# A change to a kernel

A Trainium2 kernel in raw Bass. Each change is traced through the code before it is run; then its result is given, and at the end why.

## The inputs

From the reference program:

~~~python
D_MODEL = 1024
BATCH = 1
SEQ = 2048
DEPTH = 2
DEC_BATCH = 8
DEC_SEQ = 4
PAST_LEN = 4096
PAGE_SIZE = 128
N_MIXERS = 2
N_A = (DEPTH + 1) // 2
N_B = DEPTH // 2
D_PLE = 256
EPS = 1e-6
D_RNN = D_MODEL
N_LRU_BLOCKS = 8
LRU_BLOCK = D_RNN // N_LRU_BLOCKS
CONV_W = 4
LRU_C = 8.0
HEAD_DIM = 64
N_HEADS = D_MODEL // HEAD_DIM
N_KV = N_HEADS // 4
GROUP = N_HEADS // N_KV
Q_W = N_HEADS * HEAD_DIM
KV_W = N_KV * HEAD_DIM
D_ATT = Q_W
WINDOW = 128
BLOCK = 128
ALIBI_MAX = 8.0
NEG_INF = -1e30
kernel_name = 'hybrid_rglru_swa_sink_decoder_step'
_drawn_inputs = setup_inputs
def setup_inputs(seed: int = 0) -> dict:
    key = jax.random.key(seed)
    ks = jax.random.split(key, 26)
    def nrm(k, shape, scale):
        return jax.random.normal(k, shape, jnp.float32) * scale
    a0 = jax.random.uniform(ks[20], (N_A, D_RNN), jnp.float32, 0.9, 0.999)
    s0 = a0 ** (1.0 / LRU_C)
    return {
        'x_prompt': nrm(ks[0], (BATCH, SEQ, D_MODEL), 1.0),
        'x_sample': nrm(ks[1], (DEC_BATCH, DEC_SEQ, D_MODEL), 1.0),
        'p_prompt': nrm(ks[2], (DEPTH, BATCH, SEQ, D_PLE), 1.0),
        'p_sample': nrm(ks[3], (DEPTH, DEC_BATCH, DEC_SEQ, D_PLE), 1.0),
        'state_lru_h': nrm(ks[4], (N_A, DEC_BATCH, D_RNN), 0.5),
        'state_conv': nrm(ks[5], (N_A, DEC_BATCH, CONV_W - 1, D_RNN), 1.0),
        'cache_k': nrm(ks[6], (N_B, DEC_BATCH, WINDOW, N_KV, HEAD_DIM), 1.0),
        'cache_v': nrm(ks[7], (N_B, DEC_BATCH, WINDOW, N_KV, HEAD_DIM), 1.0),
        'norm_g': 1.0 + nrm(ks[8], (DEPTH, D_MODEL), 0.02),
        'final_norm_g': 1.0 + nrm(ks[9], (D_MODEL,), 0.02),
        'ple_norm_g': 1.0 + nrm(ks[10], (DEPTH, D_MODEL), 0.02),
        'w_ple_gate': nrm(ks[11], (DEPTH, D_MODEL, D_MODEL), D_MODEL ** -0.5),
        'w_ple_proj': nrm(ks[12], (DEPTH, D_PLE, D_MODEL), D_PLE ** -0.5),
        'w_in_a': nrm(ks[13], (N_A, D_MODEL, 2 * D_RNN), D_MODEL ** -0.5),
        'conv_w_a': nrm(ks[14], (N_A, CONV_W, D_RNN), CONV_W ** -0.5),
        'conv_b_a': nrm(ks[15], (N_A, D_RNN), 0.01),
        'w_rgate': nrm(ks[16], (N_A, N_LRU_BLOCKS, LRU_BLOCK, LRU_BLOCK), LRU_BLOCK ** -0.5),
        'b_rgate': nrm(ks[17], (N_A, D_RNN), 0.01),
        'w_igate': nrm(ks[18], (N_A, N_LRU_BLOCKS, LRU_BLOCK, LRU_BLOCK), LRU_BLOCK ** -0.5),
        'b_igate': nrm(ks[19], (N_A, D_RNN), 0.01),
        'lru_lambda': jnp.log(s0) - jnp.log1p(-s0),
        'w_out_a': nrm(ks[21], (N_A, D_RNN, D_MODEL), D_RNN ** -0.5),
        'w_in_b': nrm(ks[22], (N_B, D_MODEL, Q_W + 2 * KV_W + D_ATT), D_MODEL ** -0.5),
        'sinks': nrm(ks[23], (N_B, N_HEADS), 0.5),
        'w_out_b': nrm(ks[24], (N_B, D_ATT, D_MODEL), D_ATT ** -0.5),
    }
def setup_inputs(seed=0):
    import zlib
    import numpy as np
    out = dict(_drawn_inputs(seed))
    spreads = {}
    factors = {'final_norm_g': 8.11, 'ple_norm_g': 29.313, 'b_rgate': 8.0, 'b_igate': 8.0, 'sinks': 7.054}
    for name, (base, spread) in spreads.items():
        noise = np.random.default_rng([zlib.crc32(name.encode()), seed]).standard_normal(out[name].shape)
        drawn = base * np.exp(spread * noise) if base else spread * noise
        out[name] = jnp.asarray(drawn.astype(out[name].dtype))
    for name, factor in factors.items():
        out[name] = (out[name] * factor).astype(out[name].dtype)
    return out
~~~

## The kernel

This version passes the check below. Parts that the changes do not touch are left out, as marked.

~~~python
from contextlib import ExitStack
import concourse.bass as bass
from concourse import mybir
F32 = mybir.dt.float32
F32R = mybir.dt.float32r
ALU = mybir.AluOpType
ACT = mybir.ActivationFunctionType
AX_X = mybir.AxisListType.X
D = 1024
KT = D // 128
SEQ = 2048
GROUPS = 4
TP = SEQ // GROUPS
NSEQ, ST = 8, 4
SG = NSEQ // GROUPS
TS = SG * ST
T = TP + TS
C = T // 2
TB = C - TS
TAPS = 4
PREV = TAPS - 1
SEG = PREV + ST
PAD = 2
FLAT = TP + PAD + SG * SEG
XBW = FLAT + PREV
S0 = TP + PAD
NH, HD, NKV = 16, 64, 4
WIN = 128
BLK = 128
NB = TP // BLK
NU = NB * NKV
SW = WIN + ST
EPS = 1e-6
MASKED = 1e33
ORDER = [("X", 0), ("X", 1), ("X", 2)]
# ... lines 36 to 40 left out
Z0 = len(ORDER)
for _m in range(KT):
    ORDER += [("Z", _m), ("P", _m)]
L1 = len(ORDER)
# ... lines 45 to 51 left out
Z1 = len(ORDER)
for _m in range(KT):
    ORDER += [("z", _m), ("p", _m)]
NBLK = len(ORDER)
AT = {b: c for c, b in enumerate(ORDER)}
RING, STAGE = 4, 2
AHEAD = RING - 1
assert NBLK % RING == 0 and NBLK % STAGE == 0
FILL = (KT - 2) * KT // NU
WHOLE = {max(0, -(-KT * (j - 1) // FILL) - 1): j for j in range(1, KT)}
RI_BEFORE = {2: 0, 3: 1}
RI_BEFORE.update({2 * n: n for n in range(2, KT)})
PAIR = []
# ... lines 65 to 71 left out
def before_in_pair(c):
    return next(p for p in range(c - 1, c - NBLK - 1, -1) if PAIR[p % NBLK] == PAIR[c])
FREE_HEAD = 4
def is_small(c):
    return ORDER[c % NBLK][0] in "Pp"
def slope(head):
    return 2.0 ** (-8.0 * (head + 1) / NH)
V_G0, V_G1, V_P0, V_P1, V_FIN = 0, 8, 16, 24, 32
V_CW, V_CB, V_BR, V_BI, V_LAM, V_SINK, V_SINKS = 40, 72, 80, 88, 96, 104, 120
NVEC = 124
N_IN0, N_FIN, N_PL0, N_IN1, N_PL1 = range(5)
NORMS = 5
DVE_CHAIN, ACT_CHAIN = 129, 8
class Stage:
    def __init__(self, nc, ctx, name, per, head=0, step=1):
        self.sem = ctx.enter_context(nc.semaphore(name))
        self.per, self.head, self.step = per, head, step
    def at(self, g, n):
        if isinstance(g, tuple):
            g, n = g[0], n + g[1] * self.per
        assert (isinstance(g, int) and g) or self.head + n > 0
        return g * (self.per * self.step) + (self.head + n) * self.step
def build(nc, A):
    ctx = ExitStack()
    with ctx:
        base = 16512
        place = [base]
        def sb_at(name, shape, dt, offset):
            return nc.alloc_sbuf_tensor_at(name, [128] + list(shape), dt, offset=offset)
        def sb(name, shape, dt=F32):
            n = 4
            for s in shape:
                n *= s
            off = place[0]
            place[0] += (n + 31) // 32 * 32
            return sb_at(name, shape, dt, off)
        H = sb("resid", [KT, T])
        a_at = place[0]
        Ahi = sb("a_hi", [KT, T], F32R)
        Alo = sb("a_lo", [KT, T], F32R)
        Bhi = sb("b_hi", [KT, T], F32R)
        Blo = sb("b_lo", [KT, T], F32R)
        Q = sb_at("q", [KT, T], F32, a_at)
        LR = sb("lru_or_o", [4, FLAT])
# ... lines 116 to 118 left out
        KS = sb_at("ks", [2, SG, SW], F32, p_at)
        KSX = sb_at("ks_swapped", [2, SG, SW], F32, p_at + 4 * 2 * SG * SW)
        VS = sb_at("vs", [SG, NKV * HD], F32, p_at + 8 * 2 * SG * SW)
        VN = sb_at("vs_new", [SG, NKV * HD], F32, p_at + 8 * 2 * SG * SW + 4 * SG * NKV * HD)
        assert 8 * 2 * SG * SW + 8 * SG * NKV * HD <= 16 * T
        WH = sb("w_hi", [RING, KT, 128], F32R)
        WL = sb("w_lo", [RING, KT, 128], F32R)
        WS = sb("w_stage", [STAGE, KT, 128])
        WRI = sb("w_ri", [2 * KT, 128])
        K = sb("k", [2, BLK + TP])
        KX = sb("k_swapped", [2, BLK + TP])
        V = sb("v", [1 + NB, NKV * HD])
        t_at = place[0]
        XB = sb("conv_in", [2, XBW])
        XC = sb("conv_out", [2, FLAT])
        TR = sb("gate_r", [FLAT])
        AA = sb("decay", [FLAT])
        TH = sb("decay_th", [FLAT])
        TI = sb("gate_i", [FLAT])
        SC = sb_at("scores", [3, 4, 2 * BLK], F32, t_at)
        PT = sb_at("probs_t", [2, 4 * BLK], F32, t_at + 12288)
        VT = sb_at("v_t", [2, T], F32, t_at)
        PS_ = sb_at("p_stage", [2, T], F32, t_at)
        XS = sb_at("x_stage", [2, T], F32, t_at + 8 * T)
        assert 16384 <= place[0] - t_at and 16 * T <= place[0] - t_at
        GH = sb("gate_half", [2, T])
        TG = sb("gate_tanh", [3, T])
        R = sb("inv_rms", [T])
        RN = sb("inv_rms_in0", [T])
        SQ = sb("square", [2, T])
        ACC = sb("square_sum", [T])
        ACCN = sb("square_sum_in0", [T])
        DIST = sb("dist", [2 * BLK])
        DIST0 = sb("dist_first", [2 * BLK])
        TBS = sb("bias_s", [2, SG * SW])
        IDN = sb("identity", [128])
        ONE = sb("ones", [128])
        VEC = sb("vec", [NVEC])
        C1 = sb("lru_c", [2, KT])
        EPT = sb("eps", [1])
        QS = sb("qs", [SG, NKV, 32])
        OS = sb("os", [KT, TS])
        HC = sb("h_carry", [KT])
        HST = sb("h_state", [KT, SG])
        HSO = sb("h_state_out", [KT, SG])
        CC = sb("conv_carry", [KT, PREV])
        CST = sb("conv_state", [KT, SG, PREV])
        CSO = sb("conv_state_out", [KT, SG, PREV])
        MX = sb("row_max", [4, 4])
        NM = sb("row_max_neg", [4, 4])
        ES = sb("sink_exp", [4, 4])
        DEN = sb("row_sum", [4, 4])
        SP = sb("softplus_tmp", [6, KT])
        assert place[0] <= nc.sbuf_usable_end, place[0]
        PSUM = ctx.enter_context(nc.psum_tensor("psum", [128, 8, 512], F32))
        def pair(p):
            return PSUM[:, 2 * p:2 * p + 2, 0:C]
        def halves(ap):
            return ap.rearrange("p (a c) -> p a c", a=2)
        def samples(ap):
            return ap.rearrange("p (s t) -> p s t", t=ST)
        def segments(ap):
            return ap.rearrange("p (s w) -> p s w", w=SEG)
        def stage(name, per, head=0, step=1):
            return Stage(nc, ctx, name, per, head, step)
# ... lines 184 to 204 left out
        lo = {o: stage(o + "_lo", KT) for o in ops}
        p_hi, p_lo = stage("p_hi_done", 2), stage("p_lo_done", 2)
        norms = ("in0", "fin", "pl0", "in1", "pl1")
        squared = {o: stage("sq_" + o, KT) for o in norms}
        added = {o: stage("add_" + o, KT - 1, head=int(o == "fin")) for o in norms}
        ms_done = stage("ms_done", NORMS)
        root_done = stage("root_done", NORMS)
        rn_ready = stage("rn_ready", 1)
        h_new = {o: stage("h_" + o, KT) for o in ("in1", "fin")}
        y_fin = stage("y_fin", KT)
        xc_done = stage("xc_done", KT)
        ri_done = stage("ri_done", KT)
        ri_read = stage("ri_read", KT)
        decay_done = stage("decay_done", KT)
# ... lines 219 to 242 left out
        def _(sp):
            def load_weights(g, j):
                if not (isinstance(g, int) and j < STAGE):
                    sp.wait_ge(w_lo.sem, w_lo.at(g, j - STAGE + 1))
                c, s = j % NBLK, j % STAGE
                if is_small(c):
                    n = KT * (ORDER[c][0] == "p") + ORDER[c][1]
                    sp.dma_start(WS[:, s, 0:2, :], A["w_small"][n]).then_inc(w_in[s].sem, 16)
                else:
                    n = sum(not is_small(x) for x in range(c))
                    sp.dma_start(WS[:, s, :, :], A["w_big"][n]).then_inc(w_in[s].sem, 16)
            def group_of(ap, g):
                if isinstance(g, int):
                    return ap[g]
                v = ap[bass.ds(g, 1)]
                if len(ap.shape) == 3:
                    return v.rearrange("a p x -> (a p) x")
                if len(ap.shape) == 4:
                    return v.rearrange("a p x y -> (a p) x y")
                return v.rearrange("a p x y z -> (a p) x y z")
            def load_x(g, k, group):
                if k >= 2 or not isinstance(g, int):
                    sp.wait_ge(lo["in0"].sem, lo["in0"].at(g, k - 1))
                sp.dma_start(XS[:, k % 2, :], group_of(A["x"], group)[:, k, :]).then_inc(x_in[k % 2].sem, 16)
            load_x(0, 0, 0)
            load_x(0, 1, 0)
            for dst, src in ((VEC[:], A["vec"]), (DIST[:], A["dist"][0]), (DIST0[:], A["dist"][1]),
                             (TBS[:], A["bias_s"]), (IDN[:], A["ident"]), (WRI[:], A["w_ri"])):
                sp.dma_start(dst, src).then_inc(consts_in.sem, 16)
            for j in range(STAGE):
                load_weights(0, j)
# ... lines 274 to 278 left out
            with sp.Fori(0, GROUPS) as g:
                for c in range(NBLK):
# ... lines 281 to 295 left out
                    if c == L1 + 3:
                        sp.wait_ge(proj_done.sem, proj_done.at(g, L1))
                        sp.dma_start(KS[:, :, :, 0:WIN], group_of(A["k_cache"], g)).then_inc(ks_in.sem, 16)
                        sp.dma_start(KSX[:, :, :, 0:WIN], group_of(A["k_cache_x"], g)).then_inc(ks_in.sem, 16)
# ... lines 300 to 337 left out
            def split_low(g, j):
                n = 2 if is_small(j) else KT
                pool.wait_ge(w_hi.sem, w_hi.at(g, j + 1))
                nc.gpsimd.tensor_tensor(WL[:, j % RING, 0:n, :], WS[:, j % STAGE, 0:n, :],
                                        WH[:, j % RING, 0:n, :].bitcast(F32), ALU.subtract).then_inc(w_lo.sem, 1)
            def add_square(g, o, k):
                acc = ACCN if o == "in0" else ACC
                slot = {"fin": 0, "in0": 1}.get(o, k % 2)
                pool.wait_ge(squared[o].sem, squared[o].at(g, k + 1))
                if k >= 2:
                    pool.wait_ge(added[o].sem, added[o].at(g, k - 1))
                nc.gpsimd.tensor_tensor(acc[:], acc[:], SQ[:, slot, :], ALU.add).then_inc(added[o].sem, 1)
            def y_value(g, o, i, t):
                pool.wait_ge(silu_done.sem, silu_done.at(g, i + 1))
                tg = TG[:, t % 3]
                if o == "y0":
                    nc.gpsimd.tensor_tensor(tg[:, 0:TP], tg[:, 0:TP], LR[:, t % 4, 0:TP], ALU.mult)
                    ins = nc.gpsimd.tensor_tensor(samples(tg[:, TP:T]), samples(tg[:, TP:T]),
                                                  segments(LR[:, t % 4, S0:])[:, :, PREV:], ALU.mult)
                else:
                    pool.wait_ge(o_read.sem, o_read.at(g, 4 * (t // 2) + NB))
                    nc.gpsimd.tensor_tensor(tg[:, 0:TP], tg[:, 0:TP], LR[:, t % 4, 0:TP], ALU.mult)
                    ins = nc.gpsimd.tensor_tensor(tg[:, TP:T], tg[:, TP:T], OS[:, t, :], ALU.mult)
                ins.then_inc(y_val[o].sem, 1)
            def y_low(g, o, t, dst_lo, dst_hi):
                pool.wait_ge(hi[o].sem, hi[o].at(g, t + 1))
                nc.gpsimd.tensor_tensor(dst_lo[:, t, :], TG[:, t % 3, :], dst_hi[:, t, :].bitcast(F32),
                                        ALU.subtract).then_inc(lo[o].sem, 1)
# ... lines 366 to 412 left out
        def _(act):
            chain = [0]
            def link(g, ins):
                chain[0] += 1
                ins.then_inc(act_chain.sem, 1)
                act.wait_ge(act_chain.sem, act_chain.at(g, chain[0]))
            def split_high(g, j):
                act.wait_ge(w_in[j % STAGE].sem, w_in[j % STAGE].at(g, j // STAGE + 1))
                if not (isinstance(g, int) and j < RING):
                    act.wait_ge(proj_done.sem, proj_done.at(g, j - RING + 1))
                n = 2 if is_small(j) else KT
                nc.scalar.activation(WH[:, j % RING, 0:n, :], WS[:, j % STAGE, 0:n, :], ACT.Copy).then_inc(w_hi.sem, 1)
            def square(g, o, k, src):
                acc = ACCN if o == "in0" else ACC
                slot = {"fin": 0, "in0": 1}.get(o, k % 2)
                back = 1 if o in ("fin", "in0") else 2
                if k > back:
                    act.wait_ge(added[o].sem, added[o].at(g, k - back))
                nc.scalar.activation(acc[:] if k == 0 else SQ[:, slot, :], src, ACT.Square).then_inc(squared[o].sem, 1)
            def scaled_high(g, o, k, dst, src, col):
                nc.scalar.activation(dst, src, ACT.Copy, scale=VEC[:, col:col + 1]).then_inc(hi[o].sem, 1)
            def x_tile(g, k):
                act.wait_ge(x_in[k % 2].sem, x_in[k % 2].at(g, k // 2 + 1))
                square(g, "in0", k, XS[:, k % 2, :])
                scaled_high(g, "in0", k, Ahi[:, k, :], XS[:, k % 2, :], V_G0 + k)
            def root(g, n, banks, dst):
                act.wait_ge(ms_done.sem, ms_done.at(g, n + 1))
                nc.scalar.activation(halves(dst), PSUM[:, banks:banks + 2, 0:C], ACT.Sqrt, scale=1.0 / D,
                                     bias=EPT[:, 0:1]).then_inc(root_done.sem, 1)
            def gate_tanh(g, c, o=None):
                t = ORDER[c][1]
                act.wait_ge(proj_free.sem, proj_free.at(g, c + 1))
                if o and t >= 3:
                    act.wait_ge(lo[o].sem, lo[o].at(g, t - 2))
                nc.scalar.activation(TG[:, t % 3 if o else t % 2, :], GH[:, t % 2, :], ACT.Tanh).then_inc(tanh_done.sem, 1)
            def gates(g, n):
                act.wait_ge(ri_done.sem, ri_done.at(g, n + 1))
                if n:
                    act.wait_ge(lru_done.sem, lru_done.at(g, n))
                hw = FLAT // 2
                two = lambda ap: ap.rearrange("p (a c) -> p a c", a=2)
                nc.scalar.activation(two(TI[:]), PSUM[:, 6:8, 0:hw], ACT.Tanh, scale=0.5,
                                     bias=VEC[:, V_BI + n:V_BI + n + 1])
                nc.scalar.activation(two(TR[:]), PSUM[:, 4:6, 0:hw], ACT.Tanh, scale=0.5,
                                     bias=VEC[:, V_BR + n:V_BR + n + 1]).then_inc(ri_read.sem, 1)
                act.wait_ge(ri_read.sem, ri_read.at(g, n + 1))
                nc.scalar.activation(TH[:], TR[:], ACT.Tanh, scale=C1[:, 1, n:n + 1], bias=C1[:, 1, n:n + 1])
                link(g, nc.scalar.activation(AA[:], TR[:], ACT.Exp, scale=C1[:, 0, n:n + 1], bias=C1[:, 0, n:n + 1]))
                nc.scalar.activation(TR[:], AA[:], ACT.Square).then_inc(decay_done.sem, 1)
            def decay_root(g, n):
                act.wait_ge(q2_done.sem, q2_done.at(g, n + 1))
                nc.scalar.activation(TR[:], TR[:], ACT.Sqrt, scale=0.25).then_inc(q2_root.sem, 1)
            def y_high(g, o, t, dst):
                act.wait_ge(y_val[o].sem, y_val[o].at(g, t + 1))
                nc.scalar.activation(dst[:, t, :], TG[:, t % 3, :], ACT.Copy).then_inc(hi[o].sem, 1)
            def exps(g, ev, sc, width):
                s = ev if ev == 0 else 1 + (ev - 1) % 3
                act.wait_ge(nm_ready.sem, nm_ready.at(g, ev + 1))
                for i in range(4):
                    nc.scalar.activation(sc[:, i, 0:width], sc[:, i, 0:width], ACT.Exp, bias=NM[:, s, i:i + 1],
                                         accum_out=DEN[:, s, i:i + 1])
                nc.scalar.activation(ES[:, s, :], ES[:, s, :], ACT.Exp).then_inc(exp_done.sem, 1)
            act.wait_ge(consts_in.sem, 6 * 16)
            act.wait_ge(dve_setup.sem, 2)
            nc.scalar.activation(SP[:, 1, :], SP[:, 0, :], ACT.Exp, scale=-1.0).then_inc(act_setup.sem, 1)
            act.wait_ge(dve_setup.sem, 3)
            act.wait_ge(memset_done.sem, 8)
            for j in range(STAGE):
                split_high(0, j)
            for k in range(KT):
                x_tile(0, k)
            for j in range(STAGE, AHEAD):
                split_high(0, j)
            root(0, N_IN0, 4, RN[:])
            with act.Fori(0, GROUPS) as g:
                chain[0] = 0
                for c in range(NBLK):
                    kind, m = ORDER[c]
                    if kind == "g":
                        continue
                    split_high(g, c + AHEAD)
                    if c and ORDER[c - 1][0] == "G":
                        y_high(g, "y0", ORDER[c - 1][1], Bhi)
                    if c == 1:
                        root(g, N_FIN, 6, R[:])
                    if c in RI_BEFORE:
                        gates(g, RI_BEFORE[c])
                        decay_root(g, RI_BEFORE[c])
                    if kind == "G":
                        gate_tanh(g, c, "y0")
                    if kind in "Oo":
                        o, V_P, dst = ("pl0", V_P0, Ahi) if kind == "O" else ("pl1", V_P1, Bhi)
                        act.wait_ge(proj_free.sem, proj_free.at(g, c + 1))
                        square(g, o, m, H[:, m, :])
                        scaled_high(g, o, m, dst[:, m, :], H[:, m, :], V_P + m)
                        if m == 6:
                            l = int(kind == "o")
                            act.wait_ge(p_in.sem, p_in.at(g, l + 1))
                            if l:
                                act.wait_ge(kv_out.sem, kv_out.at(g, 3))
                            nc.scalar.activation(Phi[:], PS_[:], ACT.Copy).then_inc(p_hi.sem, 1)
                    if c in (Z0, L1, Z1):
                        root(g, {Z0: N_PL0, L1: N_IN1, Z1: N_PL1}[c], 4, R[:])
                    if kind in "Zz":
                        gate_tanh(g, c)
                        if kind == "z":
                            if m == 0:
                                x_tile((g, 1), 0)
                            if m < KT - 1:
                                x_tile((g, 1), m + 1)
                            else:
                                root((g, 1), N_IN0, 4, RN[:])
                    if kind == "P":
                        act.wait_ge(h_new["in1"].sem, h_new["in1"].at(g, m + 1))
                        square(g, "in1", m, H[:, m, :])
                        scaled_high(g, "in1", m, Bhi[:, m, :], H[:, m, :], V_G1 + m)
                    if kind == "p":
                        act.wait_ge(h_new["fin"].sem, h_new["fin"].at(g, m + 1))
                        square(g, "fin", m, H[:, m, :])
                    if c in (Q1 + 1, Q1 + 2):
                        t = c - Q1 - 1
                        act.wait_ge(v_turned.sem, v_turned.at(g, t + 1))
                        nc.scalar.activation(V[:, 1:, t * 128:(t + 1) * 128],
                                             PSUM[:, 6 + t, :].rearrange("p (b f) -> p b f", f=128), ACT.Copy)
# ... lines 537 to 539 left out
                    if c == G1 - 1:
# ... lines 541 to 544 left out
                        exps(g, 1, SC[:, 0], 2 * BLK)
                        act.wait_ge(t_done.sem, t_done.at(g, 1))
                        nc.scalar.activation(PT[:, 0, :], PSUM[:, 6, :], ACT.Copy)
                        nc.scalar.activation(PT[0:ST, 1, :], PSUM[0:ST, 7, :], ACT.Copy).then_inc(pt_ready.sem, 1)
                        for u in range(NU):
                            kv, b = divmod(u, NB)
                            if u + 1 < NU:
                                exps(g, u + 2, SC[:, (u + 1) % 3], 2 * BLK)
                            act.wait_ge(t_done.sem, t_done.at(g, u + 2))
                            nc.scalar.activation(PT[:], PSUM[:, 6:8, :], ACT.Copy).then_inc(pt_ready.sem, 1)
                            if u in WHOLE:
                                split_high(g, G1 + WHOLE[u] + AHEAD)
                            act.wait_ge(o_done.sem, o_done.at(g, u + 2))
                            s = 2 * (kv % 2)
                            nc.scalar.activation(LR[:, s:s + 2, b * BLK:(b + 1) * BLK],
# ... lines 560 to 563 left out
                                    y_high(g, "y1", t, Ahi)
                            if u in WHOLE:
                                gate_tanh(g, G1 + WHOLE[u], "y1")
                        y_high(g, "y1", KT - 2, Ahi)
                        y_high(g, "y1", KT - 1, Ahi)
                assert chain[0] == ACT_CHAIN, chain[0]
            act.wait_ge(ms_done.sem, ms_done.at(GROUPS, N_FIN + 1))
            nc.scalar.activation(halves(R[:]), PSUM[:, 6:8, 0:C], ACT.Sqrt, scale=1.0 / D,
                                 bias=EPT[:, 0:1]).then_inc(root_done.sem, 1)
        @block.vector
        def _(dve):
            v = nc.vector
            chain = [0]
            def link(g, ins):
                chain[0] += 1
                ins.then_inc(dve_chain.sem, 1)
                dve.wait_ge(dve_chain.sem, dve_chain.at(g, chain[0]))
            def product(g, c):
                dve.wait_ge(proj_done.sem, proj_done.at(g, c + 1))
            def low(g, o, k, dst_lo, dst_hi, src, col):
                dve.wait_ge(hi[o].sem, hi[o].at(g, k + 1))
                v.scalar_tensor_tensor(dst_lo[:, k, :], src, VEC[:, col:col + 1], dst_hi[:, k, :].bitcast(F32),
                                       ALU.mult, ALU.subtract).then_inc(lo[o].sem, 1)
            def inverse(g, n, dst):
                dve.wait_ge(root_done.sem, root_done.at(g, n + 1))
                ins = v.reciprocal(dst, dst)
                if n == N_IN0:
                    ins.then_inc(rn_ready.sem, 1)
                else:
                    link(g, ins)
            def conv(g, n, p):
                xb = XB[:, n % 2, :]
                product(g, AT["X", n])
                seg = segments(xb[:, S0 + PREV:])
                if n == 0:
                    dve.wait_ge(state_in.sem, state_in.at(g, 2))
                    dve.wait_ge(rn_ready.sem, rn_ready.at(g, 1))
                v.tensor_copy(seg[:, :, 0:PREV], CST[:, n])
                v.tensor_copy(xb[:, 0:PREV], CC[:, n])
                v.tensor_tensor(xb[:, PREV:PREV + C], PSUM[:, 2 * p, 0:C], RN[:, 0:C], ALU.mult)
                v.tensor_tensor(xb[:, PREV + C:PREV + TP], PSUM[:, 2 * p + 1, 0:TB], RN[:, C:TP], ALU.mult)
                v.tensor_tensor(seg[:, :, PREV:], samples(PSUM[:, 2 * p + 1, TB:C]), samples(RN[:, TP:T]),
                                ALU.mult).then_inc(proj_free.sem, 1)
                dve.wait_ge(proj_free.sem, proj_free.at(g, AT["X", n] + 1))
                xc = XC[:, n % 2, :]
                link(g, v.tensor_scalar(xc, xb[:, 0:FLAT], VEC[:, V_CW + n:V_CW + n + 1],
                                        VEC[:, V_CB + n:V_CB + n + 1], ALU.mult, ALU.add))
                for k in range(1, TAPS):
                    w = V_CW + KT * k + n
                    ins = v.scalar_tensor_tensor(xc, xb[:, k:k + FLAT], VEC[:, w:w + 1], xc, ALU.mult, ALU.add)
                    if k < PREV:
                        link(g, ins)
                    else:
                        ins.then_inc(xc_done.sem, 1)
                v.tensor_copy(CC[:, n], xb[:, TP:TP + PREV])
                v.tensor_copy(CSO[:, n], seg[:, :, SEG - PREV:])
# ... lines 620 to 633 left out
            def half_gate(g, c, slot, r):
                product(g, c)
                v.scalar_tensor_tensor(halves(GH[:, slot, :]), pair(PAIR[c]), 0.5, halves(r), ALU.mult,
                                       ALU.mult).then_inc(proj_free.sem, 1)
            def silu(g, i):
                dve.wait_ge(tanh_done.sem, tanh_done.at(g, (i if i < KT else i + KT) + 1))
                tg = TG[:, i % KT % 3, :]
                v.scalar_tensor_tensor(tg, tg, 1.0, GH[:, i % 2, :], ALU.add, ALU.mult)\
                 .then_inc(silu_done.sem, 1)
            def embed(g, c, i, m, o):
                s = m % 2
                dve.wait_ge(tanh_done.sem, tanh_done.at(g, i + 1))
                product(g, c + 1)
                v.scalar_tensor_tensor(halves(GH[:, s, :]), halves(TG[:, s, :]), 1.0, pair(3), ALU.add,
                                       ALU.mult).then_inc(proj_free.sem, 1)
                dve.wait_ge(proj_free.sem, proj_free.at(g, c + 2))
                v.scalar_tensor_tensor(H[:, m, :], GH[:, s, :], 0.5, H[:, m, :], ALU.mult, ALU.add)\
                 .then_inc(h_new[o].sem, 1)
            def final(g, k):
                v.scalar_tensor_tensor(H[:, k, :], H[:, k, :], VEC[:, V_FIN + k:V_FIN + k + 1], R[:], ALU.mult,
                                       ALU.mult).then_inc(y_fin.sem, 1)
            def row_max(g, ev, sc, sink):
                s = ev if ev == 0 else 1 + (ev - 1) % 3
                link(g, v.tensor_reduce(MX[:, s, :], sc, AX_X, ALU.max))
                link(g, v.tensor_tensor(MX[:, s, :], MX[:, s, :], VEC[:, sink:sink + 4], ALU.max))
                v.tensor_scalar(NM[:, s, :], MX[:, s, :], -1.0, None, ALU.mult)
                v.tensor_tensor(ES[:, s, :], VEC[:, sink:sink + 4], MX[:, s, :], ALU.subtract).then_inc(nm_ready.sem, 1)
            def scores(g, u):
                kv, b = divmod(u, NB)
                sc = SC[:, u % 3]
                dve.wait_ge(s_done.sem, s_done.at(g, u + 2))
                for i in range(4):
                    ins = v.scalar_tensor_tensor(sc[:, i, :], DIST[:] if b else DIST0[:],
                                                 -slope(4 * kv + 2 * (i % 2) + i // 2),
                                                 PSUM[:, 4 + i // 2, (i % 2) * 2 * BLK:(i % 2 + 1) * 2 * BLK],
                                                 ALU.mult, ALU.add)
                ins.then_inc(s_read.sem, 1)
                dve.wait_ge(s_read.sem, s_read.at(g, u + 2))
                row_max(g, u + 1, sc, V_SINK + 4 * kv)
            def divide(g, ev, sc, width):
                s = ev if ev == 0 else 1 + (ev - 1) % 3
                dve.wait_ge(exp_done.sem, exp_done.at(g, ev + 1))
                link(g, v.tensor_tensor(DEN[:, s, :], DEN[:, s, :], ES[:, s, :], ALU.add))
                link(g, v.reciprocal(DEN[:, s, :], DEN[:, s, :]))
                for i in range(4):
                    ins = v.tensor_scalar(sc[:, i, 0:width], sc[:, i, 0:width], DEN[:, s, i:i + 1], None, ALU.mult)
                ins.then_inc(p_ready.sem, 1)
            n_set = [0]
            def setup(ins):
                n_set[0] += 1
                ins.then_inc(dve_setup.sem, 1)
                dve.wait_ge(dve_setup.sem, n_set[0])
# ... lines 686 to 705 left out
            setup(v.tensor_scalar(C1[:, 0, :], q, -4.0, None, ALU.mult))
            setup(v.tensor_scalar(C1[:, 1, :], q, 4.0, None, ALU.mult))
            for n in range(FREE_HEAD):
                v.memset(SP[:, n, :], 0.0).then_inc(proj_free.sem, 1)
            for k in range(KT):
                low(0, "in0", k, Alo, Ahi, XS[:, k % 2, :], V_G0 + k)
            inverse(0, N_IN0, RN[:])
            with dve.Fori(0, GROUPS) as g:
                chain[0] = 0
                dve.wait_ge(lo["in0"].sem, lo["in0"].at(g, KT))
                link(g, v.memset(XB[:, :, PREV + TP:PREV + S0], 0.0))
                for c in range(NBLK):
                    kind, m = ORDER[c]
# ... lines 719 to 747 left out
                    if kind in "Zz":
# ... lines 749 to 755 left out
                            for k in ((0, 1) if m == 0 else (m + 1,)):
                                if k < KT:
                                    low((g, 1), "in0", k, Alo, Ahi, XS[:, k % 2, :], V_G0 + k)
                        embed(g, c, i, m, "in1" if kind == "Z" else "fin")
                        if m == KT - 1 and kind == "Z":
                            low(g, "in1", m, Blo, Bhi, H[:, m, :], V_G1 + m)
                        if m == KT - 1 and kind == "z":
                            inverse((g, 1), N_IN0, RN[:])
                    if kind == "k":
                        if m == 0:
                            inverse(g, N_IN1, R[:])
                            dve.wait_ge(state_out.sem, state_out.at(g, 2))
                        p = PAIR[c]
                        product(g, c)
# ... lines 770 to 815 left out
                        for t in (K, KX):
                            v.tensor_copy(t[:, :, 0:BLK], t[:, :, TP:TP + BLK])
                        v.tensor_copy(V[:, 0, :], V[:, NB, :])
                        v.tensor_copy(DIST0[:], DIST[:]).then_inc(carry_done.sem, 1)
                assert chain[0] == DVE_CHAIN, chain[0]
            chain[0] = 0
            dve.wait_ge(root_done.sem, root_done.at(GROUPS, N_FIN + 1))
            link(GROUPS, v.reciprocal(R[:], R[:]))
            for k in range(KT):
                final(GROUPS, k)
        @block.tensor
        def _(pe):
            def project(g, c, hi_t, lo_t, ready, k0=0, k1=None):
                nk = 2 if is_small(c) else KT
                k1 = nk if k1 is None else k1
                if k0 == 0:
                    pe.wait_ge(w_lo.sem, w_lo.at(g, c + 1))
                    pe.wait_ge(proj_free.sem, proj_free.at(g, before_in_pair(c) + 1))
                s, p = c % RING, PAIR[c]
                for k in range(k0, k1):
                    if ready is not None:
                        pe.wait_ge(ready.sem, ready.at(g, k + 1))
                    for n, (w, x) in enumerate(((WH, hi_t), (WH, lo_t), (WL, hi_t))):
                        for a in range(2):
                            ins = nc.tensor.matmul(PSUM[:, 2 * p + a, 0:C], w[:, s, k, :], x[:, k, a * C:(a + 1) * C],
                                                   start=(k == 0 and n == 0), stop=(k == nk - 1 and n == 2))
                if k1 == nk:
                    ins.then_inc(proj_done.sem, 1)
            def mean_square(g, o, acc, roots):
                pe.wait_ge(added[o].sem, added[o].at(g, KT - 1))
                if roots is not None:
                    pe.wait_ge(root_done.sem, root_done.at(g, roots))
                for a in range(2):
                    ins = nc.tensor.matmul(PSUM[:, 4 + a, 0:C], ONE[:], acc[:, a * C:(a + 1) * C], start=True, stop=True)
                ins.then_inc(ms_done.sem, 1)
            def final_sum(g):
                pe.wait_ge(added["fin"].sem, added["fin"].at(g, 0))
                pe.wait_ge(proj_free.sem, proj_free.at(g, 0))
                for a in range(2):
                    ins = nc.tensor.matmul(PSUM[:, 6 + a, 0:C], ONE[:], ACC[:, a * C:(a + 1) * C], start=True, stop=True)
                ins.then_inc(ms_done.sem, 1)
            def static_wait():
                pe.wait_ge(memset_done.sem, 8)
            def gate_products(g, n):
                pe.wait_ge(xc_done.sem, xc_done.at(g, n + 1))
                if n == 0:
                    pe.wait_ge(root_done.sem, root_done.at(g, N_FIN + 1))
                else:
                    pe.wait_ge(ri_read.sem, ri_read.at(g, n))
                hw = FLAT // 2
                for w in range(2):
                    for a in range(2):
                        ins = nc.tensor.matmul(PSUM[:, 4 + 2 * w + a, 0:hw], WRI[:, w * KT + n, :],
                                               XC[:, n % 2, a * hw:(a + 1) * hw], start=True, stop=True)
                ins.then_inc(ri_done.sem, 1)
            def turn_values(g, t):
                pe.wait_ge(proj_free.sem, proj_free.at(g, AT["v", t] + 1))
                if t == 0:
                    pe.wait_ge(root_done.sem, root_done.at(g, N_IN1 + 1))
                for b in range(NB):
                    nc.tensor.transpose(PSUM[:, 6 + t, b * 128:(b + 1) * 128], VT[:, t, b * BLK:(b + 1) * BLK], IDN[:])
                for s in range(SG):
                    ins = nc.tensor.matmul(PSUM[0:ST, 4 + t, s * 128:(s + 1) * 128],
                                           VT[:, t, TP + s * ST:TP + (s + 1) * ST], IDN[:], start=True, stop=True)
                ins.then_inc(v_turned.sem, 1)
            def key_half(kv, par):
                return kv % 2 == par
            def unit_scores(g, u):
                kv, b = divmod(u, NB)
                pe.wait_ge(s_read.sem, s_read.at(g, u + 1))
                for j in range(2):
                    for par in range(2):
                        h0 = 64 * par
                        keys = K if key_half(kv, par) else KX
                        ins = nc.tensor.matmul(PSUM[:, 4 + par, j * 2 * BLK:(j + 1) * 2 * BLK],
                                               Q[h0:h0 + 64, 2 * kv + j, b * BLK:(b + 1) * BLK],
                                               keys[h0:h0 + 64, kv // 2, b * BLK:(b + 2) * BLK], start=True, stop=True)
                ins.then_inc(s_done.sem, 1)
            def unit_turn(g, u):
                pe.wait_ge(p_ready.sem, p_ready.at(g, u + 2))
                if u:
                    pe.wait_ge(o_read.sem, o_read.at(g, u))
                else:
                    pe.wait_ge(os_read.sem, os_read.at(g, 1))
                for h in range(2):
                    for i in range(4):
                        ins = nc.tensor.transpose(PSUM[:, 6 + h, i * BLK:(i + 1) * BLK],
                                                  SC[:, u % 3, i, h * BLK:(h + 1) * BLK], IDN[:])
                ins.then_inc(t_done.sem, 1)
            def unit_values(g, u):
                kv, b = divmod(u, NB)
                pe.wait_ge(pt_ready.sem, pt_ready.at(g, u + 2))
                static_wait()
                for par in range(2):
                    for h in range(2):
                        ins = nc.tensor.matmul(PSUM[64 * par:64 * par + 64, 6, 0:2 * BLK],
                                               V[:, b + h, kv * HD:(kv + 1) * HD],
                                               PT[:, h, 2 * par * BLK:2 * (par + 1) * BLK], start=(h == 0), stop=(h == 1))
                ins.then_inc(o_done.sem, 1)
            def sample_scores(g):
                for kv in range(NKV):
                    for s in range(SG):
                        for par in range(2):
                            h0 = 64 * par
                            keys = KS if key_half(kv, par) else KSX
                            ins = nc.tensor.matmul(PSUM[32 * kv:32 * kv + 32, 4 + par, s * SW:(s + 1) * SW],
                                                   QS[h0:h0 + 64, s, kv, :], keys[h0:h0 + 64, kv // 2, s, :],
                                                   start=True, stop=True)
                ins.then_inc(s_done.sem, 1)
            def sample_turn(g):
                pe.wait_ge(p_ready.sem, p_ready.at(g, 1))
                ss = SC[:, 2].rearrange("p a b -> p (a b)")
                for i in range(4):
                    nc.tensor.transpose(PSUM[:, 6, i * 128:(i + 1) * 128], ss[:, i * SW:i * SW + WIN], IDN[:])
                for i in range(4):
                    ins = nc.tensor.matmul(PSUM[0:ST, 7, i * 128:(i + 1) * 128], ss[:, i * SW + WIN:(i + 1) * SW],
                                           IDN[:], start=True, stop=True)
                ins.then_inc(t_done.sem, 1)
# ... lines 934 to 944 left out
                            ins = nc.tensor.matmul(o, VN[0:ST, s, kv * HD:(kv + 1) * HD], PT[0:ST, 1, cols],
                                                   start=False, stop=True)
                ins.then_inc(o_done.sem, 1)
            pe.wait_ge(consts_in.sem, 6 * 16)
            pe.wait_ge(memset_done.sem, 8)
            nc.tensor.matmul(PSUM[:, 0, 0:128], ONE[:], ONE[:], start=True, stop=True).then_inc(proj_done.sem, 1)
            mean_square(0, "in0", ACCN, None)
            with pe.Fori(0, GROUPS) as g:
                for c in range(NBLK):
                    kind, m = ORDER[c]
                    if c in RI_BEFORE:
                        gate_products(g, RI_BEFORE[c])
                    if c == G1 - 1:
                        pe.wait_ge(k_swapped.sem, k_swapped.at(g, 4))
                        pe.wait_ge(ks_in.sem, ks_in.at(g, 3))
                        pe.wait_ge(v_ready.sem, v_ready.at(g, 2))
                    if c == 1:
                        project(g, c, Ahi, Alo, None, 0, KT // 2)
                        final_sum(g)
                        project(g, c, Ahi, Alo, None, KT // 2)
                    elif kind in "XG":
                        project(g, c, Ahi, Alo, lo["in0"] if c == 0 else None)
                    elif kind in "Oo":
                        a, b, o = (Bhi, Blo, "y0") if kind == "O" else (Ahi, Alo, "y1")
                        if m == 0:
                            for k0, k1 in ((0, KT - 2), (KT - 2, KT)):
                                project(g, c, a, b, lo[o], k0, k1)
                                project(g, c + 1, a, b, None, k0, k1)
                        if m > 1:
                            project(g, c, a, b, None)
                    elif kind in "Pp":
                        if m == 0:
                            pe.wait_ge(p_lo.sem, p_lo.at(g, 1 + (kind == "p")))
                        project(g, c, Phi, Plo, None)
                    elif kind in "Zzkvq":
                        a, b, o = (Ahi, Alo, "pl0") if kind == "Z" else (Bhi, Blo, "pl1" if kind == "z" else "in1")
                        if c in (Z0, L1, Z1):
                            project(g, c, a, b, lo[o])
                            n = {Z0: N_PL0, L1: N_IN1, Z1: N_PL1}[c]
                            mean_square(g, o, ACC, n)
                        else:
                            project(g, c, a, b, None)
                        if c == Z1 + 2 * (KT - 1):
                            mean_square((g, 1), "in0", ACCN, 0)
                    if c == Q1:
                        turn_values(g, 0)
                    if c == Q1 + 1:
                        turn_values(g, 1)
                    if c == G1 - 1:
                        project(g, G1, Bhi, Blo, None, 0, KT // 2)
# ... lines 995 to 1015 left out
def kernel(**inputs):
# ... lines 1017 to 1020 left out
    def by_group(prompt, sample, extra=0):
        f = prompt.shape[-1]
        out = np.zeros((GROUPS + extra, T, f), np.float32)
        out[:GROUPS, :TP] = prompt.reshape(GROUPS, TP, f)
        out[:GROUPS, TP:] = sample.reshape(GROUPS, TS, f)
        return np.ascontiguousarray(out.reshape(-1, T, f // 128, 128).transpose(0, 3, 2, 1))
    def w_block(w, m):
        return w[:, m * 128:(m + 1) * 128].reshape(-1, 128, 128).transpose(1, 0, 2)
# ... lines 1029 to 1035 left out
    def cols(v):
        return v.reshape(KT, 128).T
# ... lines 1038 to 1083 left out
    aps = {k: nc.dram_tensor(k, v.shape, F32, kind="ExternalInput").ap() for k, v in arrays.items()}
    aps.update({k: nc.dram_tensor(k, v, F32, kind="ExternalOutput").ap() for k, v in outs.items()})
# ... lines 1086 to 1101 left out
~~~

## The check

Each version is built for the chip and then run in the instruction-level simulator with its race detector on. The run must end, and the outputs must be finite and agree with the reference within bounds. A version can fail by a data race, a semaphore race, a deadlock, NaN or inf, wrong values, a read of memory that it has not written, or a refusal by the build. The simulator fills memory that was never written with NaN and refuses most reads of bytes that still belong to an earlier tile. The race detector takes semaphore waits and drains, with what follows from them, as order. Queue order serves between TensorE's matmuls and transposes, except in the row-tile case below; on another engine it does not order a compute instruction's write after an earlier compute instruction's read, whatever the distance. It also counts as data races, when nothing orders them, two engines on one PSUM bank and 32-partition quadrant, reads included; two matmuls from different row tiles of one tiling mode into one bank and quadrant; and two Pool instructions in which different Q7 cores both read or both write the same 16 partitions, the cores being counted from each operand's start partition. A wait on an engine's compute instruction covers its earlier compute instructions. Most reads of SBUF or PSUM bytes last written under another tensor's name are refused, padding included.

## Change 1, to the kernel above

~~~diff
--- before.py
+++ after.py
@@ -81,7 +81,7 @@
 NVEC = 124
 N_IN0, N_FIN, N_PL0, N_IN1, N_PL1 = range(5)
 NORMS = 5
-DVE_CHAIN, ACT_CHAIN = 129, 8
+DVE_CHAIN, ACT_CHAIN = 130, 8
 class Stage:
     def __init__(self, nc, ctx, name, per, head=0, step=1):
         self.sem = ctx.enter_context(nc.semaphore(name))
@@ -209,7 +209,6 @@
         added = {o: stage("add_" + o, KT - 1, head=int(o == "fin")) for o in norms}
         ms_done = stage("ms_done", NORMS)
         root_done = stage("root_done", NORMS)
-        rn_ready = stage("rn_ready", 1)
         h_new = {o: stage("h_" + o, KT) for o in ("in1", "fin")}
         y_fin = stage("y_fin", KT)
         xc_done = stage("xc_done", KT)
@@ -483,7 +482,6 @@
                 x_tile(0, k)
             for j in range(STAGE, AHEAD):
                 split_high(0, j)
-            root(0, N_IN0, 4, RN[:])
             with act.Fori(0, GROUPS) as g:
                 chain[0] = 0
                 for c in range(NBLK):
@@ -493,6 +491,8 @@
                     split_high(g, c + AHEAD)
                     if c and ORDER[c - 1][0] == "G":
                         y_high(g, "y0", ORDER[c - 1][1], Bhi)
+                    if c == 0:
+                        root(g, N_IN0, 4, RN[:])
                     if c == 1:
                         root(g, N_FIN, 6, R[:])
                     if c in RI_BEFORE:
@@ -514,14 +514,12 @@
                     if c in (Z0, L1, Z1):
                         root(g, {Z0: N_PL0, L1: N_IN1, Z1: N_PL1}[c], 4, R[:])
                     if kind in "Zz":
-                        gate_tanh(g, c)
                         if kind == "z":
                             if m == 0:
                                 x_tile((g, 1), 0)
                             if m < KT - 1:
                                 x_tile((g, 1), m + 1)
-                            else:
-                                root((g, 1), N_IN0, 4, RN[:])
+                        gate_tanh(g, c)
                     if kind == "P":
                         act.wait_ge(h_new["in1"].sem, h_new["in1"].at(g, m + 1))
                         square(g, "in1", m, H[:, m, :])
@@ -586,18 +584,14 @@
                                        ALU.mult, ALU.subtract).then_inc(lo[o].sem, 1)
             def inverse(g, n, dst):
                 dve.wait_ge(root_done.sem, root_done.at(g, n + 1))
-                ins = v.reciprocal(dst, dst)
-                if n == N_IN0:
-                    ins.then_inc(rn_ready.sem, 1)
-                else:
-                    link(g, ins)
+                link(g, v.reciprocal(dst, dst))
             def conv(g, n, p):
                 xb = XB[:, n % 2, :]
                 product(g, AT["X", n])
                 seg = segments(xb[:, S0 + PREV:])
                 if n == 0:
                     dve.wait_ge(state_in.sem, state_in.at(g, 2))
-                    dve.wait_ge(rn_ready.sem, rn_ready.at(g, 1))
+                    inverse(g, N_IN0, RN[:])
                 v.tensor_copy(seg[:, :, 0:PREV], CST[:, n])
                 v.tensor_copy(xb[:, 0:PREV], CC[:, n])
                 v.tensor_tensor(xb[:, PREV:PREV + C], PSUM[:, 2 * p, 0:C], RN[:, 0:C], ALU.mult)
@@ -709,7 +703,6 @@
                 v.memset(SP[:, n, :], 0.0).then_inc(proj_free.sem, 1)
             for k in range(KT):
                 low(0, "in0", k, Alo, Ahi, XS[:, k % 2, :], V_G0 + k)
-            inverse(0, N_IN0, RN[:])
             with dve.Fori(0, GROUPS) as g:
                 chain[0] = 0
                 dve.wait_ge(lo["in0"].sem, lo["in0"].at(g, KT))
@@ -759,8 +752,6 @@
                         embed(g, c, i, m, "in1" if kind == "Z" else "fin")
                         if m == KT - 1 and kind == "Z":
                             low(g, "in1", m, Blo, Bhi, H[:, m, :], V_G1 + m)
-                        if m == KT - 1 and kind == "z":
-                            inverse((g, 1), N_IN0, RN[:])
                     if kind == "k":
                         if m == 0:
                             inverse(g, N_IN1, R[:])
@@ -843,7 +834,7 @@
                     ins.then_inc(proj_done.sem, 1)
             def mean_square(g, o, acc, roots):
                 pe.wait_ge(added[o].sem, added[o].at(g, KT - 1))
-                if roots is not None:
+                if roots:
                     pe.wait_ge(root_done.sem, root_done.at(g, roots))
                 for a in range(2):
                     ins = nc.tensor.matmul(PSUM[:, 4 + a, 0:C], ONE[:], acc[:, a * C:(a + 1) * C], start=True, stop=True)
@@ -948,7 +939,6 @@
             pe.wait_ge(consts_in.sem, 6 * 16)
             pe.wait_ge(memset_done.sem, 8)
             nc.tensor.matmul(PSUM[:, 0, 0:128], ONE[:], ONE[:], start=True, stop=True).then_inc(proj_done.sem, 1)
-            mean_square(0, "in0", ACCN, None)
             with pe.Fori(0, GROUPS) as g:
                 for c in range(NBLK):
                     kind, m = ORDER[c]
@@ -958,12 +948,16 @@
                         pe.wait_ge(k_swapped.sem, k_swapped.at(g, 4))
                         pe.wait_ge(ks_in.sem, ks_in.at(g, 3))
                         pe.wait_ge(v_ready.sem, v_ready.at(g, 2))
-                    if c == 1:
-                        project(g, c, Ahi, Alo, None, 0, KT // 2)
-                        final_sum(g)
-                        project(g, c, Ahi, Alo, None, KT // 2)
+                    if c < 2:
+                        ready = None if c else lo["in0"]
+                        project(g, c, Ahi, Alo, ready, 0, KT // 2)
+                        if c:
+                            final_sum(g)
+                        else:
+                            mean_square(g, "in0", ACCN, 0)
+                        project(g, c, Ahi, Alo, ready, KT // 2)
                     elif kind in "XG":
-                        project(g, c, Ahi, Alo, lo["in0"] if c == 0 else None)
+                        project(g, c, Ahi, Alo, None)
                     elif kind in "Oo":
                         a, b, o = (Bhi, Blo, "y0") if kind == "O" else (Ahi, Alo, "y1")
                         if m == 0:
@@ -978,14 +972,17 @@
                         project(g, c, Phi, Plo, None)
                     elif kind in "Zzkvq":
                         a, b, o = (Ahi, Alo, "pl0") if kind == "Z" else (Bhi, Blo, "pl1" if kind == "z" else "in1")
-                        if c in (Z0, L1, Z1):
+                        if c == L1:
+                            project(g, c, a, b, lo[o], 0, KT - 2)
+                            project(g, c + 1, a, b, None, 0, KT - 2)
+                            project(g, c, a, b, lo[o], KT - 2)
+                            mean_square(g, o, ACC, N_IN1)
+                            project(g, c + 1, a, b, None, KT - 2)
+                        elif c in (Z0, Z1):
                             project(g, c, a, b, lo[o])
-                            n = {Z0: N_PL0, L1: N_IN1, Z1: N_PL1}[c]
-                            mean_square(g, o, ACC, n)
-                        else:
+                            mean_square(g, o, ACC, {Z0: N_PL0, Z1: N_PL1}[c])
+                        elif c != L1 + 1:
                             project(g, c, a, b, None)
-                        if c == Z1 + 2 * (KT - 1):
-                            mean_square((g, 1), "in0", ACCN, 0)
                     if c == Q1:
                         turn_values(g, 0)
                     if c == Q1 + 1:
~~~

### Trace

1. Hunks in order.
 - `DVE_CHAIN` goes from 129 to 130.
 - The semaphore `rn_ready` goes.
 - ACT: the prologue `root(0, N_IN0, 4, RN[:])` goes, and `root(g, N_IN0, 4, RN[:])` appears at c == 0 (banks 4 and 5, RN, `ms_done`, `root_done`).
 - ACT in "z": `x_tile` moves ahead of `gate_tanh`, and `root((g, 1), N_IN0, ...)` goes.
 - DVE: `inverse` always links, and `conv` at n == 0 calls it. The prologue call and the `(g, 1)` call of `inverse` go.
 - PE: `if roots:` replaces `is not None`. The prologue `mean_square` and the `(g, 1)` one go. At c == 0 `mean_square(g, "in0", ACCN, 0)` stands between the halves of `project`. At L1 the projections c and c+1 interleave.

2. DVE chain count. The old `inverse` for N_IN0 did not link. The new one links once per trip, inside `conv(g, 0)`, and no other link is touched. 129 + 1 = 130 agrees with the assertion. After the loop `chain[0] = 0`, then `link(GROUPS, ...)` waits for 4*130 + 1, which the final reciprocal itself supplies. The chain is consistent.

3. Is the first trip live? Prologue ACT still runs eight `x_tile(0, k)` and prologue DVE eight `low(0, "in0", ...)`. PE at c = 0 projects k = 0..3, waits `added["in0"].at(g, 7)`, writes banks 4 and 5 and raises `ms_done` to 1. ACT at c = 0 runs `split_high(g, 3)`, whose wait on `proj_done` is `proj_done.at(g, 0)`, met by the dummy matmul of the PE prologue. It then waits for `ms_done` 1 and sets `root_done` 1. DVE in `conv(g, 0)` waits for the product and then for `root_done` 1. Nothing here waits on a later party, so the start runs.

4. Without the wait on `root_done`, can the new `mean_square` in trip g+1 overwrite banks 4 and 5 while ACT reads them for N_PL1? ACT runs `root(g, N_PL1, 4, R[:])` at Z1, before `x_tile((g, 1), 0)`. The squares signal `squared["in0"]`, Pool waits on it and signals `added["in0"]`, and PE waits for `added[o].at(g, KT - 1)`. A wait on a later ACT instruction covers the earlier root. That closes the PSUM question by way of `added`.

5. Readers after it: `gate_products` at n == 0 waits `root_done.at(g, N_FIN + 1)`. ACT issues the N_IN0 root at c = 0 and the N_FIN root at c = 1, so count 2 covers both reads. ACCN is rewritten by `x_tile((g, 1), 0)` only after ACT itself waited for this trip's `ms_done`. RN is made by ACT, inverted by DVE behind `root_done`, and `link` waits before `conv` reads it. These are ordered.

6. The z reorder. DVE's printed lines put `low((g, 1), ...)` ahead of `embed`, and `embed` waits for `tanh_done`. `x_tile` needs `x_in` and earlier `added` counts, and `load_x` needs `lo["in0"]`, which comes from the `low` calls that precede `embed`. For k = 2 at m = 1, `lo` 1 was reached at m = 0. The printed part shows no cycle. The SP lines that place these loads are left out, and so are DVE lines around `low`.

7. The L1 interleave. `project(g, c, ..., lo[o], 0, 6)` waits for six lows, then c+1 takes the same tiles without a wait, which the earlier waits cover. Then c finishes with k = 6, 7 and signals `proj_done`, then `mean_square`, then c+1 finishes and signals. The order of increments is kept, and `c != L1 + 1` prevents a repeat. The two accumulation groups would hurt each other only in one bank; the Trainium skill's PSUM page says a `first_mm` matmul clears its own whole bank in the quadrants written. PAIR is left out, so the pairs are not checked further here.

8. Totals of `ms_done`, since a prologue increment was removed. `Stage.at(g, n)` is g*5 + n with head 0.
 - Old: 1 in the prologue, then per trip `final_sum` at c = 1, Z0, L1, Z1 and the next in0, five in all. After four trips 21. A `final_sum` after the loop makes 22.
 - New: per trip in0 at c = 0, fin at c = 1, Z0, L1, Z1, again five, with no prologue. Trip 0 goes 1 to 5, trip 1 goes 6 to 10, trip 3 goes 16 to 20. Within the loop each `at(g, n + 1)` matches.
 - After the loop one `final_sum` gives 21.

9. What does ACT wait for after the loop? The unchanged line is `act.wait_ge(ms_done.sem, ms_done.at(GROUPS, N_FIN + 1))`, with N_FIN = 1, so 4*5 + 2 = 22. The old in0 sum for the nonexistent fifth group supplied the 21st count; the new code has no in0 sum for it. PE stops at 21, so ACT never starts the last Sqrt.

10. DVE meets the same shortfall: `dve.wait_ge(root_done.sem, root_done.at(GROUPS, N_FIN + 1))` also asks for 22, while the four trips give 20 roots and the last Sqrt, if it ran, would give 21. So even passing ACT would leave DVE stuck, and `final(GROUPS, k)` would never run. PE's tail lies in left-out lines, but the diff does not alter it, and the old count reaches exactly 22 with the single final sum that the numbering calls for.

11. Weighing: the loop accesses that could race are ordered by `added`, `root_done` and the chain. The tail waits are short by one on every schedule. The forecast is a hang after the last trip, with ACT waiting for `ms_done` 22 at 21 and DVE for `root_done` 22.

Verdict before the run: it deadlocks (chance of passing: 4 in 100).

### Result

The version deadlocked.

~~~text
DeadlockException: Deadlock detected!
simulate(): machine quiescent with 15 timeline(s) still parked — deadlock:
  The program has branches, so an instruction said to be still to come may never run.
  Core 0: ACT is stuck at I-2496 (Activation, kernel.py:569): ms_done (Sem145) is 21 and must be >= 22. Everything found on this core that adds to it has run; PE
~~~

## Trying a fix

Steps 9 and 10 found it: ACT at I-2496 holds `ms_done` 21 against 22, the PE part being cut. The tail must ask for the sums that exist, `at(GROUPS, N_FIN)` = 21, in ACT's `ms_done` wait and in DVE's `root_done` wait alike; no fifth-group sum is needed.

~~~diff
--- before.py
+++ after.py
@@ -566,5 +566,5 @@
                         y_high(g, "y1", KT - 1, Ahi)
                 assert chain[0] == ACT_CHAIN, chain[0]
-            act.wait_ge(ms_done.sem, ms_done.at(GROUPS, N_FIN + 1))
+            act.wait_ge(ms_done.sem, ms_done.at(GROUPS, N_FIN))
             nc.scalar.activation(halves(R[:]), PSUM[:, 6:8, 0:C], ACT.Sqrt, scale=1.0 / D,
                                  bias=EPT[:, 0:1]).then_inc(root_done.sem, 1)
@@ -811,5 +811,5 @@
                 assert chain[0] == DVE_CHAIN, chain[0]
             chain[0] = 0
-            dve.wait_ge(root_done.sem, root_done.at(GROUPS, N_FIN + 1))
+            dve.wait_ge(root_done.sem, root_done.at(GROUPS, N_FIN))
             link(GROUPS, v.reciprocal(R[:], R[:]))
             for k in range(KT):
~~~

Twenty in-loop sums plus the final one make 21, and twenty in-loop roots plus the last Sqrt make 21, so each wait still demands the very last increment. The chain count is untouched. The risk left is a fault that the hang hid: PAIR is left out, and at L1 the sum in banks 4 and 5 now falls inside the open group of c + 1. A pass is likely. Chance of passing: 86 in 100.

The patched version passed the check.

The run confirms that both tail waits can be met and that outputs agree with the reference; it was a simulator run, not one on a chip. The patch cures the fault: 21 still requires the final sum and the Sqrt behind it, and no part of the change is given up. The two hunks ran together, so DVE's need for its own rests on the code. By the count, a fifth in0 sum and root would also reach the old targets, but that was not run and would restore work the change removed.

## Why change 1 failed

A wait placed after a loop must ask for a count that the whole program supplies. Here `Stage.at` still gives 22 for both tail waits, while the changed program can supply only 21. Before the change the prologue's in0 sum and root put both semaphores one ahead of the trips, so the tail's targets were reached. A chip would be harmed too: the Trainium skill's page on debugging hangs lists unsatisfiable semaphore waits as a cause of hangs.

The trace in hindsight. Steps 8 and 9 decided it, and step 10's second shortfall, `root_done`, holds by the code; the patched version has it repaired in hunk 2.

Step 7 rested on the left-out `PAIR`, step 6 on left-out SP and DVE lines, and step 10's single final sum on PE's left-out tail. The message's 21 settles that tail count. The simulator pass of the patched version, which keeps the L1 interleave and the z reorder, leaves no fault reported there; it settles nothing about the chip.

To carry over. When a stage computed one iteration ahead is moved into the iteration that uses it, recount the counting semaphores to the end of the run and check every wait after the loop, since without the extra increment the final count can fall short of their unchanged targets.
